# A change to a kernel

A Trainium2 kernel in Tile. Each change is traced through the code before it is run; then its result is given, and at the end why.

## The inputs

From the reference program:

~~~python
D_MODEL = 1024
BATCH = 1
SEQ = 256
DEPTH = 2
GRID_W = 64
CTX_LEN = 256
D_FF = 2816
FFN_RES = 0.5
N_MOD = 9
EPS = 1e-6
CONV_CH = 512
CONV_GROUPS = 8
CONV_WIDTH = 31
NA_HEADS = 8
NA_HEAD_DIM = 64
NA_WIDTH = NA_HEADS * NA_HEAD_DIM
NA_WIN_R = 8
NA_WIN_C = 16
EVEN_IN = 2 * CONV_CH + 3 * NA_WIDTH
MIX_WIDTH = CONV_CH + NA_WIDTH
SC_WIDTH = D_MODEL
SC_CONV = 3
N_EVEN = (DEPTH + 1) // 2
N_ODD = DEPTH // 2
kernel_name = "hybrid_conformer_natten_shortconv_dit"
_first_inputs = setup_inputs
_narrow_inputs = setup_inputs
~~~

The reference program's inputs, by name, type and shape:

~~~text
x: float32 [1, 256, 1024]
c: float32 [1, 1024]
ctx: float32 [1, 256, 1024]
c_ctx: float32 [1024]
w_mod: float32 [2, 1024, 9216]
b_mod: float32 [2, 9216]
norm_g: float32 [2, 6, 1024]
ff1_w_gu: float32 [2, 1024, 5632]
ff1_w_down: float32 [2, 2816, 1024]
ff2_w_gu: float32 [2, 1024, 5632]
ff2_w_down: float32 [2, 2816, 1024]
ev_w_in: float32 [1, 1024, 2560]
ev_w_out: float32 [1, 1024, 1024]
ev_dw_w: float32 [1, 31, 512]
ev_dw_b: float32 [1, 512]
ev_ln_g: float32 [1, 512]
ev_ln_b: float32 [1, 512]
ev_rpb: float32 [1, 8, 15, 31]
od_w_in: float32 [1, 1024, 3072]
od_conv_w: float32 [1, 3, 1024]
od_w_out: float32 [1, 1024, 1024]
~~~

## The kernel

This version passes the check below. Parts that the changes do not touch are left out, as marked.

~~~python
from contextlib import ExitStack
import numpy as np
import concourse.bass as bass
import concourse.tile as tile
from concourse import mybir
from concourse.masks import make_identity
from concourse._compat import with_exitstack
F32 = mybir.dt.float32
F32R = mybir.dt.float32r
BF16 = mybir.dt.bfloat16
AF = mybir.ActivationFunctionType
ALU = mybir.AluOpType
AX = mybir.AxisListType
P = 128
D = 1024
KD = D // P
S = 256
DFF = 2816
NF = DFF // P
CONV = 512
CT = CONV // P
TAPS = 31
PADT = TAPS // 2
HEADS = 8
DH = 64
GRID_W = 64
ROWS = S // GRID_W
WIN_R = 8
WIN_C = 16
EPS = 1e-6
NEG = -1e30
NTILE = 16
CHUNK = NTILE * P
SPLIT = 4
PIECE = CHUNK // SPLIT
_FLOW = [
    ("ff1_0", 33), ("ev_in", 10), ("ev_out", 4), ("ff2_0", 33),
    ("ff1_1", 33), ("od_in", 12), ("od_out", 4), ("ff2_1", 33),
]
NMODB = 128
HEAD = 3
TAIL = 6
MOD_PE = (0, 1, 2, 4, 6)
PARTS0 = (4, 4, 4, 5, 5)
EV_ORDER = (6, 4, 5, 0, 1, 2, 3, 7)
EV_TAIL = 4
RING = 12
LEAD = 6
DEEP = 22
BACK = 1.2
RAW = CHUNK // 2
@with_exitstack
def hybrid_kernel(ctx: ExitStack, tc: tile.TileContext, xT, ctxT, xtok, crow, smalls, wmoda, wmodb, wflow, bias,
                  out):
    nc = tc.nc
    const = ctx.enter_context(tc.tile_pool(name="const", bufs=1))
    big = ctx.enter_context(tc.tile_pool(name="big", bufs=1))
    wraw = ctx.enter_context(tc.tile_pool(name="wraw", bufs=4))
    dram = ctx.enter_context(tc.tile_pool(name="rows", bufs=1, space=bass.MemoryType.DRAM))
    work = ctx.enter_context(tc.tile_pool(name="work", bufs=2))
    small = ctx.enter_context(tc.tile_pool(name="small", bufs=4))
    psum = ctx.enter_context(tc.tile_pool(name="psum", bufs=1, space=bass.MemoryType.PSUM))
    pin = [False]
    clk = {"pe": 0.0, "dv": 0.0, "ac": 0.0}
    def cols(ap):
        n = 1
        for v in ap.shape[1:]:
            n *= v
        return n
    def cost_pe(nm, a, kw):
        x = kw["rhs"] if "rhs" in kw else a[1]
        n = cols(x) if nm == "matmul" else P
        d = max(n / 2400 + 0.013, 0.112)
        if nm == "matmul" and x.dtype == F32:
            d = 4 * n / 2400
        clk["pe"] += d
    def cost_dv(nm, a, kw):
        o = kw["out"] if "out" in kw else a[0]
        n = cols(a[1]) if nm == "tensor_reduce" else cols(o)
        clk["dv"] = max(clk["dv"], clk["pe"]) + (0.2 if nm == "scalar_tensor_tensor" and n > 8 else 0.15) + n / 930             + (0.14 if "accum_out" in kw else 0)
    def cost_ac(nm, a, kw):
        clk["ac"] = max(clk["ac"], clk["pe"]) + 0.2 + n_ac(a, kw) / 1200 + (0.2 if "accum_out" in kw else 0)
    def n_ac(a, kw):
        return cols(kw["out"] if "out" in kw else a[0])
    class Engine:
        def __init__(self, eng, cost=None):
            self.eng, self.cost = eng, cost
        def __getattr__(self, nm):
            f = getattr(self.eng, nm)
            def call(*a, **kw):
                ins = f(*a, **kw)
                if pin[0]:
                    tc.keep_in_program_order(ins)
                    if self.cost:
                        self.cost(nm, a, kw)
                return ins
            return call
    PE, DV, AC = Engine(nc.tensor, cost_pe), Engine(nc.vector, cost_dv), Engine(nc.scalar, cost_ac)
    PO, SY = Engine(nc.gpsimd), Engine(nc.sync)
    tasks = []
    filler = [None]
    def both():
        return max(clk["dv"], clk["ac"])
    def spawn(gen, urgent=False):
        tasks.append([clk["pe"], len(tasks), gen, urgent])
    def tick():
        while tasks:
            due = [x for x in tasks if x[0] <= clk["pe"]]
            if not due:
                break
            x = min(due, key=lambda x: x[0])
            r = next(x[2], None)
            if r is None:
                tasks.remove(x)
            else:
                x[0] = max(r, clk["pe"] + 0.01)
        while filler[0] and filler[0]():
            pass
    def need(cond):
        for _ in range(5000):
            if cond():
                return
            clk["pe"] = max(clk["pe"], min(x[0] for x in tasks))
            tick()
        raise AssertionError("a task that waits for what never comes")
    rot = {}
    def bank(kind):
        n = rot.get(kind, 0)
        rot[kind] = n + 1
        tag = f"P{n % 6}" if kind == "mm" else f"P{6 + n % 2}"
        return psum.tile([P, 512], F32, name=kind, tag=tag)
    free = [f"P{n}" for n in (6, 7)]
    held = {}
    def take(name="mm"):
        need(lambda: free)
        tag = free.pop(0)
        ps = psum.tile([P, 512], F32, name=name, tag=tag)
        held[id(ps)] = (tag, ps)
        return ps
    def give(*ps):
        for b in ps:
            free.append(held.pop(id(b))[0])
    sm_in = const.tile([P, 416], F32, name="sm_in")
    nc.sync.dma_start(out=sm_in, in_=smalls)
    crow_t = work.tile([4, 512], F32, name="gs")
    nc.sync.dma_start(out=crow_t, in_=crow)
    cut = {}
    o = 0
    for nm, n in (("cc", 16), ("bm", 144), ("g", 96), ("dw", 124), ("dv", 12), ("ow", 24)):
        cut[nm] = sm_in[:, o:o + n]
        o += n
    cc = cut["cc"].rearrange("p (k v) -> p k v", v=2)
    bm = cut["bm"].rearrange("p (l c k) -> p l c k", l=2, k=KD)
    g = cut["g"].rearrange("p (l c k) -> p l c k", l=2, k=KD)
    dw = cut["dw"].rearrange("p (c d) -> p c d", d=TAPS)
    dv = cut["dv"].rearrange("p (n c) -> p n c", c=CT)
    ow = cut["ow"].rearrange("p (n c) -> p n c", c=KD)
    mean = const.tile([P, P], F32, name="mean")
    nc.vector.memset(mean, 1.0 / D)
    ident = const.tile([P, P], F32, name="ident")
    make_identity(nc, ident)
    nhalf = const.tile([P, 8], F32, name="nhalf")
    nc.vector.memset(nhalf, -0.5)
    cst = big.tile([P, KD, 32], F32, name="cst", tag="F")
    nc.vector.memset(cst, 0.0)
    nc.scalar.activation(cst[:, :, 0:2], cc, AF.Silu)
    sel = const.tile([P, 32], F32, name="sel")
    nc.vector.tensor_reduce(sel, ident.rearrange("p (g m) -> p m g", m=32), axis=AX.X, op=ALU.add)
    cb = const.tile([P, 2, D], F32, name="cb")
    cbf = cb.rearrange("p v d -> p (v d)")
    for n in range(4):
        ps = bank("mm")
        nc.tensor.matmul(ps, lhsT=ident[0:4, n:n + 1].to_broadcast([4, P]), rhs=crow_t, start=True, stop=True)
        nc.scalar.activation(cbf[:, n * 512:(n + 1) * 512], ps, AF.Silu)
    def page(name, n, shape=None, dt=F32):
        return big.tile(shape or [P, D], dt, name=name, tag=n)
    xlc = [page("xlc", f"Y{n}", [P, 2, 512]) for n in range(4)]
    mraw = const.tile([P, 2, 2, 9, KD], F32, name="mrw")
    junk = const.tile([P, D], BF16, name="junk")
    ajunk = const.tile([P, D], BF16, name="ajunk")
    def mod_dot(row, l, v, ch, j):
        DV.scalar_tensor_tensor(junk, row, 1.0, cb[:, v, :], op0=ALU.mult, op1=ALU.mult,
                                accum_out=mraw[:, l, v, ch, j:j + 1])
    mod_list = [(0, ch, (0, 1), j) for ch in (2, 3, 4) for j in range(KD)]
    mod_list += [(0, ch, (0,), j) for ch in (5, 6, 7, 8) for j in range(KD)]
    mod_list += [(1, ch, (0,), j) for ch in range(9) for j in range(KD)]
    mods = {"next": 0, "turn": 0, "here": [], "end": 0, "slots": ()}
    def mod_load():
        n = mods["next"]
        if n < mods["end"]:
            mods["next"] = n + 1
            cur = page("mr", mods["slots"][mods["turn"] % len(mods["slots"])])
            mods["turn"] += 1
            PO.dma_start(out=cur, in_=wmodb[n])
            l, ch, conds, j = mod_list[n]
            mods["here"].append([cur, l, ch, list(conds), j])
    def mod_begin(n, slots):
        assert not mods["here"]
        mods.update(end=min(mods["next"] + n, len(mod_list)), slots=slots, turn=0)
        for _ in slots:
            mod_load()
    def bg(n):
        for _ in range(n):
            if not mods["here"]:
                return
            cur, l, ch, conds, j = mods["here"][0]
            mod_dot(cur, l, conds.pop(0), ch, j)
            if not conds:
                mods["here"].pop(0)
                mod_load()
    def mod_pre(l, v, k):
        a = const.tile([P, KD], F32, name=f"a{l}{v}{k}")
        b = const.tile([P, KD], F32, name=f"b{l}{v}{k}")
        t = small.tile([P, KD], F32, name="mt")
        DV.tensor_add(t, mraw[:, l, v, 3 * k + 1, :], bm[:, l, 3 * k + 1, :])
        DV.scalar_tensor_tensor(a, t, 1.0, g[:, l, 2 * k, :], op0=ALU.add, op1=ALU.mult)
        DV.tensor_add(b, mraw[:, l, v, 3 * k, :], bm[:, l, 3 * k, :])
        return a, b
    def mod_post(l, v, k, res):
        p = const.tile([P, KD], F32, name=f"p{l}{v}{k}")
        t = small.tile([P, KD], F32, name="mt")
        DV.tensor_add(t, mraw[:, l, v, 3 * k + 2, :], bm[:, l, 3 * k + 2, :])
        DV.scalar_tensor_tensor(p, t, res, g[:, l, 2 * k + 1, :], op0=ALU.mult, op1=ALU.mult)
        return p
    def stash(vecs, name, then):
        n = KD * len(vecs)
        both_ = small.tile([P, 3 * KD], F32, name="vecs", bufs=1)
# ... lines 228 to 232 left out
        turned_ = work.tile([P, S], F32, name="full")[:, :P]
        AC.copy(turned_[:n, :], pt[:n, :P])
        give(pt)
        flat = dram.tile([n, P], F32, name=f"row{name}")
        PO.dma_start(out=flat, in_=turned_[:n, :])
        yield clk["pe"] + 6
        then(flat)
    def row_of(flat, i, slot):
        row = page("pr", slot)
        PO.dma_start(out=row, in_=flat[i * KD:(i + 1) * KD, :].rearrange("k p -> (k p)").partition_broadcast(P))
        return row
    def rows(vecs, name, slots_):
        out_ = []
        spawn(stash(vecs, name, lambda flat: out_.extend(row_of(flat, i, slot) for i, slot in enumerate(slots_))))
        return out_
# ... lines 248 to 254 left out
    PIECES = total * SPLIT
    slots = [f"R{n}" for n in range(RING)]
    casts, owner, lent = {}, {}, {}
    feedst = {"done": 0, "cast": 0, "at": 0, "hold": None, "auto": 0}
    def load(m):
        if m < 2 * total and m not in raws:
            raws[m] = wraw.tile([P, RAW], F32, name="wr")
            SY.dma_start(out=raws[m], in_=wflow[m // 2][:, m % 2 * RAW:(m % 2 + 1) * RAW])
# ... lines 263 to 284 left out
    def feed(n):
        f = feedst
        got = False
        while f["done"] < min(n, PIECES):
# ... lines 289 to 292 left out
            f["done"] = e + 1
            clk["dv"] = max(clk["dv"], casts[e])
            DV.tensor_sub(chunks[e][:, 1, :], raws[e // 2][:, e % 2 * PIECE:(e % 2 + 1) * PIECE],
                          chunks[e][:, 0, :].bitcast(F32))
            got = True
        return got
    def wtile(name, i, w=1):
        p, o = divmod(offs[name] * NTILE + i, NTILE // SPLIT)
        f = feedst
        f["at"] = p
        feed(p + max(1, f["auto"]))
        assert p < f["done"], (name, i)
        tick()
        return chunks[p][:, 0, o * P:(o + w) * P], chunks[p][:, 1, o * P:(o + w) * P]
    def gap(e, d):
        t = max(clk[e], clk["pe"])
        return clk[e] < clk["pe"] + BACK and not any(t < x[0] < t + d - 0.2 and x[3] for x in tasks)
    def more(lead=20):
        f = feedst
        if f["cast"] > f["done"] and f["done"] < f["at"] + lead and gap("dv", 0.69)                 and casts[f["done"]] < max(clk["dv"], clk["pe"]) + 0.1:
            return feed(f["done"] + 1)
        return f["cast"] < min(f["done"] + 2, f["at"] + lead + 1) and gap("ac", 0.62) and cast(f["cast"] + 1)
    def mm3(ps, w, xh, xlo, start, stop, check=False):
        wh, wl = w
        PE.matmul(ps, lhsT=wh, rhs=xh, start=start, stop=False, skip_group_check=check)
        PE.matmul(ps, lhsT=wh, rhs=xlo, start=False, stop=False, skip_group_check=check)
        PE.matmul(ps, lhsT=wl, rhs=xh, start=False, stop=stop, skip_group_check=check)
    def tok(ps, nt):
        return ps.rearrange("p (t n) -> p t n", n=P)[:, :nt, 0]
    def power(s, nt):
        r = small.tile([P, 2], F32, name="rr")
        nc.gpsimd.tensor_tensor(r, s, nhalf[:, :nt], op=ALU.pow)
        return r
    def spread(r, nt):
        bc = bank("bc")
        for t in range(nt):
            nc.tensor.matmul(bc[:, t * P:(t + 1) * P], lhsT=r[:, t:t + 1].to_broadcast([P, P]), rhs=ident,
                             start=True, stop=True)
        return bc
    def rstd(ss):
        u = small.tile([P, 1], F32, name="uu")
        if ss.shape[1] == 1:
            DV.tensor_scalar(u, ss, EPS, None, op0=ALU.add)
        else:
            DV.scalar_tensor_tensor(u, ss[:, 0:1], EPS, ss[:, 1:2], op0=ALU.add, op1=ALU.add)
        r = small.tile([P, 1], F32, name="rr1")
        PO.tensor_tensor(r, u, nhalf[:, :1], op=ALU.pow)
        return r
    POW = 1.2
    def square(ss, n, y):
        AC.activation(ajunk[:, :y.shape[1]], y, AF.Square, scale=1.0 / 32, accum_out=ss[:, n:n + 1])
    half = lambda n: slice(n * 512, (n + 1) * 512)
    def update(yw, r, x, out_t=None):
        s2 = small.tile([P, 2], F32, name="s2")
        for n in range(2):
            DV.scalar_tensor_tensor(x[:, half(n)], yw[:, half(n)], r, x[:, half(n)], op0=ALU.mult, op1=ALU.add)
            if out_t is None:
                clk["ac"] = both()
                square(s2, n, x[:, half(n)])
            else:
                SY.dma_start(out=out_t[:, half(n)], in_=x[:, half(n)])
        return s2
    def rows3(ps, src, k, ts, w, start, stop):
        wh, wl = w
        PE.matmul(ps, lhsT=src[:, 0, ts], rhs=wh, start=start, stop=False)
        PE.matmul(ps, lhsT=src[:, 0, ts], rhs=wl, start=False, stop=False)
        PE.matmul(ps, lhsT=src[:, 1, ts], rhs=wh, start=False, stop=stop)
    TS = (slice(0, P), slice(P, 2 * P))
    def kpages(name):
        return [page(name, f"A{n}", [P, 2, 2, S], F32R) for n in range(4)]
    def at_k(pages_, k):
        return pages_[k // 2][:, :, k % 2, :]
    class Out:
        def __init__(self, name, base, src, K, tail, rows_, out_t=None, fill=None, lend=("A0", "A1", "A2", "A3", "M1", "M2", "M3")):
            self.rows, self.out_t = rows_, out_t
            self.ready = [0, 0]
            self.h = None
            first = (offs[name] * NTILE + base + (K - tail) * KD) // 4
            w = lambda k, n: wtile(name, base + (k * KD + n * 4 if k < K - tail else
                                                 (K - tail) * KD + (n * tail + k - K + tail) * 4), 4)
            lent.update({first + n: tag for n, tag in enumerate(lend)})
            self.y = y = [[take() for _ in range(2)] for _ in range(2)]
            self.yw = [page("yw", f"Y{t}") for t in range(2)]
            for k in range(K - tail):
                feedst.update(hold=(offs[name] * NTILE + base + k * KD) // 4, auto=max(feedst["auto"], min(DEEP, DEEP + 1 - K + tail + k)))
                for t in range(2):
                    for n in range(2):
                        rows3(y[t][n], src(k), k, TS[t], w(k, n), k == 0, False)
            feedst["hold"] = first
            filler[0] = fill or more
            need(lambda: self.rows)
            self.filled, self.mark = [0, 0], 0
            for t in range(2):
                spawn(self.chain(t), True)
                for n in range(2):
                    for k in range(K - tail, K):
                        rows3(y[t][n], src(k), k, TS[t], w(k, n), False, k == K - 1)
                    self.filled[t] = n + 1
                feedst.update(hold=None, auto=0, at=first)
            if out_t is None:
                self.h = kpages("hin")
            else:
                need(lambda: not tasks)
        def chain(self, t):
            y, yw, x, ss = self.y[t], self.yw[t], xt[t], small.tile([P, 2], F32, name="ss")
            for n in range(2):
                while self.filled[t] <= n or self.mark < t:
                    yield clk["pe"] + 0.2
                square(ss, n, y[n])
                clk["dv"] = both()
                DV.tensor_mul(yw[:, half(n)], y[n], self.rows[0][:, half(n)])
                give(y[n])
                yield both() + 0.1
            r = rstd(ss)
            if self.out_t is not None:
                self.mark = 1
            yield clk["dv"] + POW
            s2 = update(yw, r, x, self.out_t and self.out_t[t])
            if self.out_t is not None:
                return
            a, b = self.rows[1:]
            for n in range(2):
                DV.tensor_mul(yw[:, half(n)], x[:, half(n)], a[:, half(n)])
            self.mark = 1
            yield both() + 0.1
            r = rstd(s2)
            yield clk["dv"] + POW
            for c0, c1 in ((0, 2), (2, 4), (4, 8)):
                c = slice(c0 * P, c1 * P)
                DV.scalar_tensor_tensor(yw[:, c], yw[:, c], r, b[:, c], op0=ALU.mult, op1=ALU.add)
            yield clk["dv"] - 1.1
            while self.h is None:
                yield clk["pe"] + 0.3
            for c0, c1 in ((0, 2), (2, 4), (4, 8)):
                while len(free) < (2 if c0 == 0 else 1):
                    yield clk["pe"] + 0.2
                pts = [take("bc")] if c0 != 2 else pts[1:]
                if c0 == 0:
                    pts.append(take("bc"))
                pt = pts[0]
                for p, e0, e1 in ((pts[0], 0, 2), (pts[1], 2, 4)) if c0 == 0 else ((pt, 4, 8),) if c0 == 4 else ():
                    for k in range(e0, e1):
                        PE.transpose(p[:, (k - e0) * P:(k - e0 + 1) * P], yw[:, k * P:(k + 1) * P], ident)
                pv = pt[:, :(c1 - c0) * P].rearrange("p (q t) -> p q t", t=P)
                for c in range(c0, c1, 2):
                    pg = self.h[c // 2][:, :, :, TS[t]]
                    AC.copy(pg[:, 0], pv[:, c - c0:c - c0 + 2, :])
                    casts[-1 - c] = clk["ac"]
                for c in range(c0, c1, 2):
                    pg = self.h[c // 2][:, :, :, TS[t]]
                    clk["dv"] = max(clk["dv"], casts[-1 - c])
                    DV.tensor_sub(pg[:, 1], pv[:, c - c0:c - c0 + 2, :], pg[:, 0].bitcast(F32))
                give(pt)
                self.ready[t] = c1
                if c0 == 2:
                    yield clk["pe"] + 0.3
        def head(self, name, t):
            first = offs[name] * SPLIT
            feedst.update(hold=None if t else first, at=first)
            p4, p2 = take(), take()
            h = self.h
            for k in range(0, KD, 2):
                need(lambda: self.ready[t] >= k + 2)
                for i in range(2):
                    rows3(p4, at_k(h, k + i), k, TS[t], wtile(name, 6 * k + 4 * i, 4), k + i == 0, k + i == KD - 1)
# ... lines 458 to 461 left out
    def steady():
        filler[0] = None
        feedst["auto"] = LEAD
    def gate_up(dst_h, dst_l, pg, pu, T):
        s = work.tile([P, 512], F32, name="gs")
        AC.activation(s[:, :T], pg, AF.Silu)
        h = work.tile([P, 512], F32, name="gh")
        DV.tensor_mul(h[:, :T], s[:, :T], pu)
        AC.copy(dst_h, h[:, :T])
        DV.tensor_sub(dst_l, h[:, :T], dst_h.bitcast(F32))
    def lat_mid():
        B = big.tile([P, 2, 8, S], F32R, name="Hb", tag="B")
        C = big.tile([P, 2, 6, S], F32R, name="Hc", tag="C")
        Dd = big.tile([P, 2, 6, S], F32R, name="Hd", tag="D")
        Fb = big.tile([P, 2, 2, S], F32R, name="Hf", tag="F")
        def H(f):
            for t, n in ((C, 6), (Dd, 6), (B, 8), (Fb, 2)):
                if f < n:
                    return t[:, :, f, :]
                f -= n
        return H, C
    def half_step(prev, name, l, k, nmod, twice, pre, out_t=None):
        H, C = lat_mid()
        heads = []
        def head_mm(t):
            p4, p2 = prev.head(name, t)
            s = work.tile([P, 512], F32, name="gs")
            h = work.tile([P, 512], F32, name="gh")
            AC.activation(s[:, :S], p4[:, :S], AF.Silu)
            DV.tensor_mul(h[:, :S], s[:, :S], p4[:, S:])
            AC.activation(s[:, S:S + P], p2[:, :P], AF.Silu)
            DV.tensor_mul(h[:, S:S + P], s[:, S:S + P], p2[:, P:S])
            give(p4, p2)
            heads.append(h)
        def head_turn(t):
            pt = take("bc")
            for f in range(HEAD):
                PE.transpose(pt[:, f * P:(f + 1) * P], heads[t][:, f * P:(f + 1) * P], ident)
            pv = pt.rearrange("p (f t) -> p f t", t=P)[:, :HEAD, :]
            AC.copy(C[:, 0, 0:HEAD, TS[t]], pv)
            DV.tensor_sub(C[:, 1, 0:HEAD, TS[t]], pv, C[:, 0, 0:HEAD, TS[t]].bitcast(F32))
            give(pt)
# ... lines 504 to 528 left out
    def load_mod(j):
        if j % 4 > 1:
            wm[j] = wme[2 * (j % 2):2 * (j % 2) + 2]
        else:
            wm[j] = [page("mr", f"M{j % 2 * 2 + u}") for u in range(2)]
        for u in range(2):
            nc.sync.dma_start(out=wm[j][u], in_=wmoda[j][:, u * D:(u + 1) * D])
# ... lines 536 to 543 left out
    bm1 = const.tile([P, KD], F32, name="bm1")
    nc.vector.tensor_scalar(bm1, bm[:, 0, 1, :], 1.0, None, op0=ALU.add)
    shift_scale = {}
    def mod_tile(j):
        aj = small.tile([P, 2], F32, name="aj")
        bj = small.tile([P, 2], F32, name="bj")
        if j in MOD_PE:
# ... lines 551 to 555 left out
            rows = work.tile([P, S], F32, name="full")
# ... lines 557 to 569 left out
    def mod_h(j):
        aj, bj = shift_scale[j]
        xn = work.tile([P, 512], F32, name="gh")
        nc.vector.tensor_mul(xn, xlc[j // 2][:, j % 2, :], rb)
        for v in range(2):
            nc.scalar.activation(xn[:, v * S:(v + 1) * S], xn[:, v * S:(v + 1) * S], AF.Identity,
                                 scale=aj[:, v:v + 1], bias=bj[:, v:v + 1])
        nc.scalar.copy(hh(j), xn)
        nc.vector.tensor_sub(hl[:, j, :], xn, hh(j).bitcast(F32))
    sxx = []
    st = bank("bc")
    HK = KD // 2
    for v in range(2):
        sq = big.tile([P, KD, S], F32, name="sq0", tag="C" if v == 0 else "D")
# ... lines 584 to 593 left out
        s = const.tile([P, 2], F32, name=f"sx{v}")
        nc.vector.tensor_scalar(s, tok(st, 4)[:, 2 * v:2 * v + 2], EPS, None, op0=ALU.add)
        sxx.append(s)
    rb = work.tile([P, 512], F32, name="gs")
# ... lines 598 to 603 left out
    hl = big.tile([P, KD, 512], F32R, name="hl0", tag="B")
# ... lines 605 to 629 left out
    ev_vec = []
    def chain0(t):
# ... lines 632 to 635 left out
        ss = small.tile([P, 2], F32, name="ss")
# ... lines 637 to 641 left out
        r = rstd(ss[:, 0:1])
        yield clk["dv"] + POW
        s2 = update(y, r, x)
        yield both() + 0.1
        r = rstd(s2)
        yield clk["dv"] + POW
        for n in range(4):
            if n % 2 == 0:
                AC.activation(y[:, half(n // 2)], x[:, half(n // 2)], AF.Copy, scale=r)
                yield clk["ac"] + 0.1
            while not free:
                yield clk["pe"] + 0.2
            pt = take("bc")
            for q in range(2):
                PE.transpose(pt[:, q * P:(q + 1) * P], y[:, n * S + q * P:n * S + (q + 1) * P], ident)
            full = work.tile([P, S], F32, name="xn", bufs=3)
            for q in range(2):
                k = 2 * n + q
                AC.activation(full[:, q * P:(q + 1) * P], pt[:, q * P:(q + 1) * P], AF.Identity,
                              scale=a[:, k:k + 1], bias=b[:, k:k + 1])
            give(pt)
            clk["ac"] = both()
            fv = full.rearrange("p (q t) -> p q t", t=P)
            pg = hs[t // 2][n][:, :, :, TS[t % 2]]
            AC.copy(pg[:, 0], fv)
            clk["dv"] = both()
            DV.tensor_sub(pg[:, 1], fv, pg[:, 0].bitcast(F32))
            kq[t] = 2 * n + 2
    for pi, nf in enumerate(parts):
        last = pi == len(parts) - 1
        Hh0 = big.tile([P, 6, 512], F32R, name="Hh0", tag="C")
        Hl0 = big.tile([P, 6, 512], F32R, name="Hl0", tag="D")
        for f in range(nf):
            if pi == 0 and f < 3:
                pg, pu = grp[f]
            else:
                pg, pu = take(), take()
                for gu, ps in ((0, pg), (1, pu)):
                    for k in range(KD):
# ... lines 681 to 684 left out
            gate_up(Hh0[:, f, :], Hl0[:, f, :], pg, pu, 512)
            give(pg, pu)
            if last and f == 2:
                bg(100)
                prow = rows([mod_post(0, v, 0, 0.5) for v in range(2)], "p00", ("M0", "M1"))
            if last and f == 3:
                spawn(stash([mod_post(0, 0, 1, 1.0), *mod_pre(0, 0, 2)], "ev", ev_vec.append))
        base += nf * 16
        if last:
            pre = [mod_pre(0, v, 1) for v in range(2)]
            hla = kpages("hla")
            hcb = big.tile([P, 2, KD, S], F32R, name="hct", tag="B")
# ... lines 697 to 699 left out
        for t in range(4):
            ts = slice(t * P, (t + 1) * P)
            if t == 3:
                feedst.update(hold=None, at=feedst["hold"])
            if last and t:
                feedst["auto"] = 2
            y = [take() for _ in range(2)]
            for n in range(2):
                for k in range(nf):
                    wh, wl = wtile("ff1_0", base + (n * nf + k) * 4, 4)
                    PE.matmul(y[n], lhsT=Hh0[:, k, ts], rhs=wh, start=k == 0, stop=False)
                    PE.matmul(y[n], lhsT=Hh0[:, k, ts], rhs=wl, start=False, stop=False)
                    PE.matmul(y[n], lhsT=Hl0[:, k, ts], rhs=wh, start=False, stop=k == nf - 1)
                c = half(n)
                if pi == 0:
                    AC.copy(yp[t][:, c], y[n])
                else:
                    DV.tensor_add(yp[t][:, c], y[n], yp[t][:, c])
                give(y[n])
            if not last and t:
                bg(2)
            if last:
                spawn(chain0(t))
        base += KD * nf
    PADW = S + 2 * PADT
    bufC = big.tile([P, 3072], F32, name="bufC", tag="C")
    bufD = big.tile([P, 3072], F32, name="bufD", tag="D")
    qT = bufC[:, 0:CT * S].rearrange("p (c t) -> p c t", t=S)
    kT = bufC[:, CT * S:CT * S + CT * 512].rearrange("p (c t) -> p c t", t=512)
    vv = bufD[:, 0:2048].rearrange("p (c t) -> p c t", t=512)
    acc = bufD[:, 2048:3072].rearrange("p (c t) -> p c t", t=S)
    avs = [big.tile([P, n, PADW], F32, name="av", tag=tag) for n, tag in ((3, "F"), (1, "R12"))]
    av = [avs[i // 3][:, i % 3, :] for i in range(CT)]
    dvh = const.tile([P, 2, CT], F32, name="dvh")
    DV.tensor_scalar(dvh, dv[:, 1:3, :], 0.5, None, op0=ALU.mult)
    dwh = const.tile([P, CT, TAPS], F32, name="dwh")
    DV.tensor_scalar(dwh, dw, 0.5, None, op0=ALU.mult)
    def pad(x):
        DV.memset(x[:, :, 0:PADT], 0.0)
        DV.memset(x[:, :, PADT + S:], 0.0)
    for a2 in avs:
        pad(a2)
    st_ = {"av": 0, "conv": set(), "q": 0, "k": 0, "v": 0, "begun": 0, "done": 0, "turned": 0, "pv": 0}
    mixed = set()
    pages = {}
    def mix(k):
        m = k // 2
        if m not in pages:
            pages[m] = page("mix", ("X2", "X3", "M1", "A3")[m], [P, 2, 2, S], F32R)
        return pages[m][:, :, k % 2, :]
    def taps():
        for i in range(CT):
            for d in range(TAPS):
                while st_["av"] <= i:
                    yield False
                src = av[i][:, d:d + S]
                if d == 0:
                    DV.tensor_scalar(acc[:, i, :], src, dwh[:, i, 0:1], dv[:, 0, i:i + 1],
                                     op0=ALU.mult, op1=ALU.add)
                else:
                    DV.scalar_tensor_tensor(acc[:, i, :], src, dwh[:, i, d:d + 1], acc[:, i, :],
                                            op0=ALU.mult, op1=ALU.add)
                yield True
            st_["conv"].add(i)
    tap = taps()
    def mixer_fill():
        return more(5) or (clk["dv"] < clk["pe"] + BACK and next(tap, False)) or more()
    turned = lambda: min(kq) == KD
    late = {}
    def mixer_pages():
        if not late:
            late["pTs"] = [page("pTs", f"Y{m}", [P, 4, S]) for m in range(2)]
            dgb = page("dgb", "Y2")
            late["dgs"] = dgb[:, 0:512].rearrange("p (n t) -> p n t", t=P)
            late["blk"] = dgb[:, 512:640]
            late["vc"] = page("vc", "Y3", [P, CT, S])
            DV.memset(late["blk"], 0.0)
            for q in range(2):
                DV.memset(late["blk"][q * DH:(q + 1) * DH, q * DH:(q + 1) * DH], 1.0 / DH)
    normed = set()
    def groups():
        for n in range(CT):
            while not (st_["conv"] - normed) or not turned():
                yield clk["pe"] + 0.5
            i = min(st_["conv"] - normed)
            normed.add(i)
            yield both() + 0.2
            mixer_pages()
            blk, vc = late["blk"], late["vc"]
            while not free:
                yield clk["pe"] + 0.2
            ps = take()
            mu, sv = ps[:, :S], ps[:, S:]
            PE.matmul(mu, lhsT=blk, rhs=acc[:, i, :], start=True, stop=True)
            yield clk["pe"] + 0.3
            DV.tensor_sub(vc[:, i, :], acc[:, i, :], mu)
            sq = work.tile([P, S], F32, name="xn", bufs=3)
            clk["ac"] = both()
            AC.activation(sq, vc[:, i, :], AF.Square)
            yield clk["ac"] + 0.1
            for t in range(2):
                PE.matmul(sv[:, t * P:(t + 1) * P], lhsT=sq[:, t * P:(t + 1) * P], rhs=blk, start=True, stop=True)
            yield clk["pe"] + 0.3
            s4 = small.tile([P, 2, 2], F32, name="s4")
            DV.tensor_scalar(s4, sv.rearrange("p (t g n) -> p t g n", t=2, g=2)[:, :, :, 0], EPS, None, op0=ALU.add)
            rv = small.tile([P, 2, 2], F32, name="rv")
            PO.tensor_tensor(rv, s4, nhalf[:, :4].rearrange("p (t g) -> p t g", g=2), op=ALU.pow)
            yield clk["dv"] + POW
            for t in range(2):
                for q in range(2):
                    PE.matmul(mu[q * DH:(q + 1) * DH, t * P:(t + 1) * P], lhsT=rv[:, t, q:q + 1].to_broadcast([P, DH]),
                              rhs=ident, start=True, stop=True)
            yield clk["pe"] + 0.3
            vn = work.tile([P, S], F32, name="xn", bufs=3)
            DV.tensor_mul(vn, vc[:, i, :], mu)
            give(ps)
            clk["ac"] = both()
            hv = work.tile([P, S], F32, name="xn", bufs=3)
            AC.activation(hv, vn, AF.Identity, scale=dvh[:, 0, i:i + 1], bias=dvh[:, 1, i:i + 1])
            th = work.tile([P, S], F32, name="full")
            AC.activation(th, hv, AF.Tanh)
            yield clk["ac"] + 0.1
            ya = work.tile([P, S], F32, name="full")
            DV.scalar_tensor_tensor(ya, th, 1.0, hv, op0=ALU.add, op1=ALU.mult)
            m = mix(i)
            clk["ac"] = both()
            AC.copy(m[:, 0, :], ya)
            clk["dv"] = both()
            DV.tensor_sub(m[:, 1, :], ya, m[:, 0, :].bitcast(F32))
            mixed.add(i)
    bts = {}
    ev_rows = []
    def unit(n):
        i, t = divmod(n, 2)
        while i not in bts or st_["k"] <= i or st_["begun"] < n or st_["done"] < n - 1 or len(free) < 2:
            yield clk["pe"] + 0.2
        st_["begun"] = n + 1
        ps = [take() for _ in range(2)]
        for m in range(2):
            r = slice(m * DH, (m + 1) * DH)
            PE.matmul(ps[m], lhsT=qT[r, i, t * P:(t + 1) * P], rhs=kT[r, i, :], start=True, stop=True)
        yield clk["pe"] - 0.5
        att = []
        for m in range(2):
            mn = small.tile([P, 2], F32, name="mx")
            DV.tensor_reduce(mn[:, 0:1], ps[m][:, S:], axis=AX.X, op=ALU.min)
            DV.tensor_tensor_reduce(out=ps[m][:, :S], in0=ps[m][:, :S], in1=bts[i][:, m, t, :], scale=1.0,
                                    scalar=mn[:, 0:1], op0=ALU.add, op1=ALU.min, accum_out=mn[:, 1:2])
            pr = work.tile([P, 512], F32, name="gs" if m else "gh")
            sm = small.tile([P, 1], F32, name="sm")
            clk["ac"] = both()
            AC.activation(pr, ps[m], AF.Exp, scale=-1.0, bias=mn[:, 1:2], accum_out=sm)
            give(ps[m])
            att.append((pr, sm))
        if t == 1 and i + 1 < CT:
            spawn(bias_load(i + 1))
        if t == 1 and i >= 2:
            ev_rows.append(row_of(ev_vec[0], i - 1, f"M{i}"))
        yield clk["ac"] + 0.1
        for m in range(2):
            rc = small.tile([P, 1], F32, name="rc")
            DV.reciprocal(rc, att[m][1])
            clk["ac"] = both()
            AC.activation(late["dgs"][:, (2 * t + m) % 4, :], ident, AF.Copy, scale=rc)
        yield clk["ac"] + 0.1
        while len(free) < 2:
            yield clk["pe"] + 0.2
        pts = []
        for m in range(2):
            pt = take("bc")
            for kt in range(4):
                PE.matmul(pt[:, kt * P:(kt + 1) * P], lhsT=att[m][0][:, kt * P:(kt + 1) * P],
                          rhs=late["dgs"][:, (2 * t + m) % 4, :], start=True, stop=True)
            pts.append(pt)
        while st_["pv"] < i or st_["turned"] < n:
            yield clk["pe"] + 0.2
        for m in range(2):
            AC.copy(late["pTs"][m][:, :, t * P:(t + 1) * P], pts[m].rearrange("p (k q) -> p k q", q=P))
            give(pts[m])
        st_["turned"] = n + 1
        st_["done"] = n + 1
        if t == 0:
            return
        yield clk["ac"] + 0.1
        while not free or st_["v"] < 4 or (i >= 2 and st_["k"] < CT):
            yield clk["pe"] + 0.2
        po = take()
        for kt in range(4):
            for m in range(2):
                h = 2 * i + m
                PE.matmul(po[m * DH:(m + 1) * DH, :S], lhsT=vv[:, kt, h * DH:(h + 1) * DH],
                          rhs=late["pTs"][m][:, kt, :], start=(kt == 0), stop=(kt == 3))
        st_["pv"] = i + 1
        yield clk["pe"] + 0.3
        m = mix(CT + i)
        AC.copy(m[:, 0, :], po[:, :S])
        clk["dv"] = both()
        DV.tensor_sub(m[:, 1, :], po[:, :S], m[:, 0, :].bitcast(F32))
        give(po)
        mixed.add(CT + i)
    def bias_load(i):
        bt = page("bt", f"M{2 + i % 2}", [P, 2, 2, S])
        PO.dma_start(out=bt, in_=bias[i])
        yield clk["pe"] + 7
        for m in range(2):
            PO.tensor_scalar(bt[:, m], bt[:, m], -1.0, None, op0=ALU.mult)
            yield clk["pe"] + 1
        bts[i] = bt
    filler[0] = mixer_fill
    spawn(groups())
    for i in range(CT):
        ps = take()
        for u in range(2):
            for k in range(KD):
                need(lambda: min(kq[:2]) > k)
                mm3(ps[:, u * S:(u + 1) * S], wtile("ev_in", (i * 2 + u) * KD + k), at_k(hla, k)[:, 0], at_k(hla, k)[:, 1],
                    k == 0, k == KD - 1)
        th = work.tile([P, S], F32, name="full")
        AC.activation(th, ps[:, S:], AF.Tanh, scale=0.5)
        DV.scalar_tensor_tensor(av[i][:, PADT:PADT + S], th, 1.0, ps[:, :S], op0=ALU.add, op1=ALU.mult)
        give(ps)
        st_["av"] = i + 1
    for i in range(CT):
        ps = take()
        for k in range(KD):
            mm3(ps[:, :S], wtile("ev_in", 64 + i * KD + k), at_k(hla, k)[:, 0], at_k(hla, k)[:, 1], k == 0, k == KD - 1)
        AC.mul(qT[:, i, :], ps[:, :S], -DH ** -0.5)
        give(ps)
    spawn(bias_load(0))
    for t in range(4):
        ps = take()
        for k in range(KD):
            need(lambda: kq[t] > k)
            if t == 0 and k == 0:
                feedst["hold"] = (offs["ev_in"] * NTILE + 96) // 4
            if t == 3 and k == 0:
                feedst.update(hold=None, at=feedst["hold"])
            rows3(ps, at_k(hs[t // 2], k), k, TS[t % 2], wtile("ev_in", 96 + 4 * k, 4), k == 0, k == KD - 1)
        AC.copy(vv[:, t, :], ps)
        give(ps)
        st_["v"] = t + 1
    need(turned)
    mixer_pages()
    for n in range(2 * CT):
        spawn(unit(n))
    for i in range(CT):
        ps = take()
        for k in range(KD):
            for v in range(2):
                mm3(ps[:, v * S:(v + 1) * S], wtile("ev_in", 128 + i * KD + k), at_k(hs[v], k)[:, 0], at_k(hs[v], k)[:, 1],
                    k == 0 and v == 0, k == KD - 1, True)
        AC.copy(kT[:, i, :], ps)
        give(ps)
        st_["k"] = i + 1
    ev_rows.insert(0, row_of(ev_vec[0], 0, "M0"))
    def src(k):
        need(lambda: EV_ORDER[k] in mixed)
        return mix(EV_ORDER[k])
    post = Out("ev_out", 0, src, KD, EV_TAIL, ev_rows, None, mixer_fill, ("A0", "A1", "A2"))
    slots[:0] = ["X2", "X3", "R12"]
    post = half_step(post, "ff2_0", 0, 2, 19, (), (1, 0))
    post = half_step(post, "ff1_1", 1, 0, 19, (), (1, 1))
    zp = big.tile([P, KD, S + 2], F32, name="zp", tag="B")
    DV.memset(zp[:, :, 0:1], 0.0)
    DV.memset(zp[:, :, S + 1:], 0.0)
    mixo = [big.tile([P, 2, KD // 2, S], F32R, name=f"mixo{n}", tag="CD"[n]) for n in range(2)]
    mx = lambda j: mixo[j // 4][:, :, j % 4, :]
    def short_conv(j, pbv, pcv=None, pxv=None):
        if pcv is not None:
            cs = work.tile([P, S], F32, name="full")
            AC.copy(cs, pcv)
            DV.tensor_mul(zp[:, j, 1:S + 1], cs, pxv)
        o = work.tile([P, S], F32, name="xn", bufs=3)
        DV.tensor_scalar(o, zp[:, j, 0:S], ow[:, 0, j:j + 1], None, op0=ALU.mult)
        for d in (1, 2):
            DV.scalar_tensor_tensor(o, zp[:, j, d:d + S], ow[:, d, j:j + 1], o, op0=ALU.mult, op1=ALU.add)
        y = work.tile([P, S], F32, name="xn", bufs=3)
        DV.tensor_mul(y, o, pbv)
        AC.copy(mx(j)[:, 0, :], y)
        DV.tensor_sub(mx(j)[:, 1, :], y, mx(j)[:, 0, :].bitcast(F32))
    bT = page("bT", "F", [P, 2, S])
    heads = []
    def od_head(t):
        p4, p2 = post.head("od_in", t)
        cx = p4.rearrange("p (j u t) -> p j u t", u=2, t=P)
        z = work.tile([P, 512], F32, name="gh")
        zv = z[:, :S].rearrange("p (j t) -> p j t", t=P)
        cs = work.tile([P, 512], F32, name="gs")
        cv = cs[:, :S].rearrange("p (j t) -> p j t", t=P)
        AC.copy(cv, cx[:, :, 0, :])
        DV.tensor_mul(zv, cv, cx[:, :, 1, :])
        AC.copy(z[:, S:], p2[:, :S])
        give(p4, p2)
        heads.append(z)
    def od_turn(t):
        pt = take("bc")
        for f in range(4):
            PE.transpose(pt[:, f * P:(f + 1) * P], heads[t][:, f * P:(f + 1) * P], ident)
        pv = pt.rearrange("p (f t) -> p f t", t=P)
        AC.copy(zp[:, 0:2, 1 + t * P:1 + (t + 1) * P], pv[:, 0:2, :])
        AC.copy(bT[:, :, TS[t]], pv[:, 2:4, :])
        give(pt)
    for t in range(2):
        od_head(t)
# ... lines 1004 to 1006 left out
    for j in range(2, KD):
        feedst["auto"] = LEAD + max(0, j - 3) * 2
        pcx, pb = take(), take()
        dst = (pcx[:, :S], pcx[:, S:], pb[:, :S])
        for u, ps in enumerate(dst):
# ... lines 1012 to 1018 left out
        short_conv(j, dst[2], dst[0], dst[1])
        give(pcx, pb)
        bg(1)
        if j == 4:
            bg(100)
            od_rows = rows([mod_post(1, 0, 1, 1.0), *mod_pre(1, 0, 2)], "od", ("M0", "Y2", "Y3"))
    post = Out("od_out", 0, mx, KD, TAIL, od_rows)
    half_step(post, "ff2_1", 1, 2, 8, (), None, out)
def _wtiles(w, order):
    return [w[k * P:(k + 1) * P, n * P:(n + 1) * P] for n, k in order]
def _pack(tiles):
    n = len(tiles) // NTILE
    a = np.stack([np.asarray(t) for t in tiles]).reshape(n, NTILE, P, P)
    return np.ascontiguousarray(a.transpose(0, 2, 1, 3)).reshape(n, P, CHUNK)
def _head(four, two):
    return [(n, k + i) for k in range(0, KD, 2) for c in (four, two) for i in range(2) for n in c]
def _tail(ks, tail):
    ks = list(ks)
    return ([(j, k) for k in ks[:-tail] for j in range(KD)]
            + [(4 * n + j, k) for n in range(2) for k in ks[-tail:] for j in range(4)])
def _ffn_tiles(gu, down, parts):
    out, f0 = [], 0
    for nf in parts:
        for f in range(f0, f0 + nf):
            if f == 0 and len(parts) == 1:
                out += _wtiles(gu, _head((0, 1, NF, NF + 1), (2, NF + 2)))
            elif f == 0:
# ... lines 1046 to 1069 left out
    rows = first.transpose(3, 4, 2, 0, 1).reshape(KD, P, 2 * D)
    a["wmoda"] = np.stack([cols[j] if j in MOD_PE else rows[j] for j in range(KD)])
    rows = np.concatenate([wm[0][:, 16 * P:].T, wm[1].T], axis=0)
# ... lines 1073 to 1091 left out
def _bias(rpb):
    kr = min(WIN_R, ROWS)
    r, w = np.divmod(np.arange(S), GRID_W)
    rs = np.clip(r - kr // 2, 0, ROWS - kr)
    cs = np.clip(w - WIN_C // 2, 0, GRID_W - WIN_C)
    inside = ((r[None] >= rs[:, None]) & (r[None] < rs[:, None] + kr)
              & (w[None] >= cs[:, None]) & (w[None] < cs[:, None] + WIN_C))
    q, k = np.nonzero(inside)
    b = np.full((HEADS, S, S), NEG, dtype=rpb.dtype)
    b[:, q, k] = rpb[:, r[k] - r[q] + WIN_R - 1, w[k] - w[q] + WIN_C - 1]
    return np.ascontiguousarray(b.reshape(4, 2, 2, P, S).transpose(0, 3, 1, 2, 4))
_INS = ["xT", "ctxT", "xtok", "crow", "small", "wmoda", "wmodb", "wflow", "bias"]
def kernel(**inputs):
# ... lines 1105 to 1109 left out
    for name in _INS:
        arr = np.ascontiguousarray(host[name])
        arrays[f"in_{name}"] = arr
        args.append(nc.dram_tensor(f"in_{name}", arr.shape, mybir.dt.from_np(arr.dtype), kind="ExternalInput").ap())
    args.append(nc.dram_tensor("out", (2, P, D), F32, kind="ExternalOutput").ap())
# ... lines 1115 to 1120 left out
~~~

## The check

Each version is built for the chip and then run in the instruction-level simulator with its race detector on. The run must end, and the outputs must be finite and agree with the reference within bounds. A version can fail by a data race, a semaphore race, a deadlock, NaN or inf, wrong values, a read of memory that it has not written, or a refusal by the build. The simulator fills memory that was never written with NaN and refuses most reads of bytes that still belong to an earlier tile. Tile gives a tile its slot at its first write; tiles of one tag take their slots in the order in which the code first writes them, while other ready work may be reordered; a deadlock over slots is found when the kernel is built.

## Change 1, to the kernel above

~~~diff
--- before.py
+++ after.py
@@ -42,7 +42,7 @@
 TAIL = 6
 MOD_PE = (0, 1, 2, 4, 6)
 PARTS0 = (4, 4, 4, 5, 5)
-EV_ORDER = (6, 4, 5, 0, 1, 2, 3, 7)
+EV_ORDER = (6, 4, 5, 1, 0, 2, 3, 7)
 EV_TAIL = 4
 RING = 12
 LEAD = 6
@@ -99,6 +99,7 @@
     PO, SY = Engine(nc.gpsimd), Engine(nc.sync)
     tasks = []
     filler = [None]
+    idle_pe = [None]
     def both():
         return max(clk["dv"], clk["ac"])
     def spawn(gen, urgent=False):
@@ -120,6 +121,9 @@
         for _ in range(5000):
             if cond():
                 return
+            if idle_pe[0] and min(x[0] for x in tasks) > clk["pe"] + 0.3 and idle_pe[0]():
+                tick()
+                continue
             clk["pe"] = max(clk["pe"], min(x[0] for x in tasks))
             tick()
         raise AssertionError("a task that waits for what never comes")
@@ -380,7 +384,7 @@
                         rows3(y[t][n], src(k), k, TS[t], w(k, n), k == 0, False)
             feedst["hold"] = first
             filler[0] = fill or more
-            need(lambda: self.rows)
+            need(lambda: len(self.rows) == (1 if out_t else 3))
             self.filled, self.mark = [0, 0], 0
             for t in range(2):
                 spawn(self.chain(t), True)
@@ -728,8 +732,8 @@
     kT = bufC[:, CT * S:CT * S + CT * 512].rearrange("p (c t) -> p c t", t=512)
     vv = bufD[:, 0:2048].rearrange("p (c t) -> p c t", t=512)
     acc = bufD[:, 2048:3072].rearrange("p (c t) -> p c t", t=S)
-    avs = [big.tile([P, n, PADW], F32, name="av", tag=tag) for n, tag in ((3, "F"), (1, "R12"))]
-    av = [avs[i // 3][:, i % 3, :] for i in range(CT)]
+    avs = [big.tile([P, n, PADW], F32, name="av", tag=tag) for n, tag in ((3, "F"), (1, "M0"))]
+    av = [avs[1][:, 0, :]] + [avs[0][:, i, :] for i in range(3)]
     dvh = const.tile([P, 2, CT], F32, name="dvh")
     DV.tensor_scalar(dvh, dv[:, 1:3, :], 0.5, None, op0=ALU.mult)
     dwh = const.tile([P, CT, TAPS], F32, name="dwh")
@@ -748,7 +752,7 @@
             pages[m] = page("mix", ("X2", "X3", "M1", "A3")[m], [P, 2, 2, S], F32R)
         return pages[m][:, :, k % 2, :]
     def taps():
-        for i in range(CT):
+        for i in range(1, CT):
             for d in range(TAPS):
                 while st_["av"] <= i:
                     yield False
@@ -761,6 +765,27 @@
                                             op0=ALU.mult, op1=ALU.add)
                 yield True
             st_["conv"].add(i)
+    diag = big.tile([P, 8, P], F32, name="diag", tag="R12")
+    laid = []
+    def lay():
+        d = len(laid)
+        if d < TAPS:
+            PO.tensor_scalar(diag[:, d % 8, :], ident, dwh[:, 0, d:d + 1], None, op0=ALU.mult)
+            laid.append(max(laid[-1] if laid else 0, clk["pe"]) + 0.8)
+    def taps_pe():
+        for _ in range(8):
+            lay()
+        ps = take()
+        for d in range(TAPS):
+            while laid[d] > clk["pe"]:
+                yield False
+            PE.matmul(ps[:, :S], lhsT=diag[:, d % 8, :], rhs=av[0][:, d:d + S], start=d == 0, stop=d == TAPS - 1)
+            lay()
+            yield True
+        AC.activation(acc[:, 0, :], ps[:, :S], AF.Identity, bias=dv[:, 0, 0:1])
+        give(ps)
+        st_["conv"].add(0)
+    tap_pe = taps_pe()
     tap = taps()
     def mixer_fill():
         return more(5) or (clk["dv"] < clk["pe"] + BACK and next(tap, False)) or more()
@@ -950,8 +975,13 @@
                     k == 0 and v == 0, k == KD - 1, True)
         AC.copy(kT[:, i, :], ps)
         give(ps)
+        idle_pe[0] = lambda: next(tap_pe, False)
         st_["k"] = i + 1
-    ev_rows.insert(0, row_of(ev_vec[0], 0, "M0"))
+    def first_row():
+        while 0 not in st_["conv"] or len(ev_rows) < 2:
+            yield clk["pe"] + 0.5
+        ev_rows.insert(0, row_of(ev_vec[0], 0, "M0"))
+    spawn(first_row())
     def src(k):
         need(lambda: EV_ORDER[k] in mixed)
         return mix(EV_ORDER[k])
~~~

### Trace

1. The diff by hunks.
   - `EV_ORDER` exchanges entries 3 and 4: channel 1 now comes before channel 0.
   - `idle_pe` is a new one-entry hook.
   - `need` calls the hook when every task is more than 0.3 away.
   - `Out` now waits for a row count of 1 or 3 instead of any row.
   - `avs[1]`, `[P,1,286]`, moves from tag `R12` to `M0`, and `av[0]` becomes that tile.
   - `taps` runs over channels 1 to 3.
   - `diag [P,8,P]` is a new tile on tag `R12`, with `lay` (GpSimd) and `taps_pe` (TensorE, one taken bank, then ScalarE into `acc[:, 0, :]`).
   - The hook is set in the `kT` loop.
   - The row on `M0` is now requested by a task, `first_row`.

2. Space. `M0` already holds `[P, D]` F32 pages of 4096 bytes; `av[0]` needs 286*4 = 1144. `diag` is 8*128*4 = 4096 bytes on `R12`. That tag later serves as a weight slot through `slots[:0] = ["X2", "X3", "R12"]`, and a piece there is 2*512*4 = 4096 bytes. No slot grows.

3. Index mapping. `av = [avs[1][:, 0, :]] + [avs[0][:, i, :] for i in range(3)]` gives four entries, and `ev_in` writes `av[i][:, PADT:PADT + S]` for i = 0..3. `pad(a2)` zeroes columns 0..14 and 271..285 of both tiles. Every column that a tap reads, d..d+255 with d up to 30, lies within 0..285 and is written.

4. Does `M0` still belong to `prow[0]` when `pad` first writes `av[0]`? `prow` takes `("M0", "M1")`, and `pad` runs after the last `spawn(chain0(t))` with no tick between, so `chain0(3)` is traced wholly after `pad`. If it read `M0`, the VectorE memset would wait on a later VectorE read, a deadlock. The two rows are `mod_post(0, v, ...)` for v = 0, 1, with the second on `M1`. Token blocks 2 and 3 are the context half by `hs[t // 2]`, which would use v = 1. The lines of `chain0` that name the row are left out. For blocks 0 and 1, `chain0(1)` is spawned before the 2*5*3 matmuls of t = 2 and again t = 3, each `wtile` ticking, so its early reads are traced before `pad`. What is printed shows no conflict.

5. Later use of `M0`. The next tile there is `row_of(ev_vec[0], 0, "M0")`. `first_row` holds it until `0 not in st_["conv"]` is false, and `st_["conv"].add(0)` follows all 31 matmuls on `av[0]`. So all readers of `av[0]` are traced before the DMA that replaces it, and Tile orders that DMA after them.

6. `diag` by hand. Eight `lay()` calls write slots 0..7 for taps 0..7. Trip d = 0 multiplies by slot 0, then `lay()` writes tap 8 into slot 0. Trip d = 15 reads slot 7, then writes tap 23 there. Trip d = 22 reads slot 6 and writes tap 30; from d = 23 `if d < TAPS` stops laying. Trip d = 30 reads slot 6, which holds tap 30. `laid[d]` always exists. Each rewrite follows its reader in program order, so the tracked dependency covers the reuse.

7. Operands. `lay` takes SBUF `ident` and an SBUF `[P,1]` slice of `dwh`, writing SBUF, so GpSimd does not touch PSUM, which the Trainium skill's PSUM page forbids it. Each core reads its own partitions. The matmul has F32 on both sides, 256 columns, 1 KiB in a 2 KiB bank. `ident` is zero off the diagonal and `av` finite, so each output row m is the sum of `dwh[m,0,d]*av[m,d+t]`. The ScalarE line adds `dv[:, 0, 0:1]`, the bias that `taps` used. The arithmetic matches the old channel 0.

8. Accumulation over interruptions. `taps_pe` yields between matmuls, and other groups run meanwhile. Does another `start=True` clear this bank? The PSUM page of the Trainium skill says a first matmul clears only the bank that it writes. `take()` removes the tag from `free`, and `give(ps)` comes after the ScalarE read, so no other group gets that bank.

9. Re-entry. `taps_pe` calls `take()`, which calls `need`, which may call `next(tap_pe)` on a running generator and raise. This needs `free` to be empty at the first call. The hook fires only if all tasks are beyond pe + 0.3. Units waiting for banks or turns poll at pe + 0.2, and a unit holding `ps` yields `clk["pe"] - 0.5`; while holding `po` it yields exactly pe + 0.3, which is not greater. So the first call comes with no unit holding a bank. `Out` then has four and `groups` at most one. The printed `free` starts with two tags, while `Out` alone needs four, so it is extended later; eight physical banks would leave three.

10. Does the hook ever run to the end? Once units finish, `groups` and `first_row` poll every 0.5. If aligned, the distance is 0.5 and the hook fires; if their offset lay between 0.2 and 0.3 it would not, and `need` would exhaust its 5000 trips. Each fired matmul advances `clk["pe"]` by 4*256/2400 = 0.43, and the non-polling yields of `groups` move the offset, so lock-in is narrow. When `laid[d] > clk["pe"]` yields False, `need` advances the clock, so that wait ends.

11. Rows. `first_row` also waits for `len(ev_rows) < 2` to end; units with i = 2 and 3 append rows 1 and 2, then row 0 goes in at index 0. Length 3 meets `len(self.rows) == (1 if out_t else 3)`, and the order is post, a, b. `od_rows` has one post and two pre vectors, so 3. The lists in `half_step` are left out; `pre` of `None` with `out` fits one row.

12. Order of mixing. `src(3)` now needs channel 1, which `taps` does first. Channel 0 at k = 4 is in the tail, after the row wait, which itself implies conv 0. `groups` chooses `min(st_["conv"] - normed)`, so four channels still get done once each. Page `X2` holds channels 0 and 1 in separate slices, and the late write of slice 0 does not disturb slice 1.

13. `R12` handover: weight pieces enter it only after `slots[:0]`, which follows `Out`, which cannot pass without row 0 and hence all `diag` reads. That closes it.

14. Weighing. The riskiest new access is the `M0` write by `pad`, closed by the `("M0", "M1")` split and the block order, with part of `chain0` unseen. The polling offset of step 10 is a lesser doubt. No certain fault was found, so the forecast is that the version passes.

Verdict before the run: it passes the check (chance of passing: 77 in 100).

### Result

The version passed the check.

## Why change 1 passed

A near version deadlocked:

~~~text
DeadlockException: Deadlock detected!
Tile wr_4486 (needed by I-4487, InstDMACopy from kernel.py::91) is waiting for a slot of tag 'wr' (without tag= or offset=, a tile's tag is its name) of pool 'wraw' (bufs=4); all of that tag's slots are held by wr_3929, wr_4114, wr_4281, wr_4393.
Tile pr_4370 (needed by I-4371, InstDMACopy from kernel.py::91) is waiting for a slot of tag 'M0' of pool 'big' (bufs=1); all of that tag's slots are held by av_3160.
Tile mm_4462 (needed by I-4463, InstMatmult from kernel.py::91) is waiting for a slot of tag 'P6' of pool 'psum' (bufs=1); all of that tag's slots are held by mm_4428.
[cut]
~~~

From that version to this one:

~~~diff
--- before.py
+++ after.py
@@ -43,5 +43,5 @@
 MOD_PE = (0, 1, 2, 4, 6)
 PARTS0 = (4, 4, 4, 5, 5)
-EV_ORDER = (6, 4, 5, 0, 1, 2, 3, 7)
+EV_ORDER = (6, 4, 5, 1, 0, 2, 3, 7)
 EV_TAIL = 4
 RING = 12
@@ -385,5 +385,5 @@
             feedst["hold"] = first
             filler[0] = fill or more
-            need(lambda: self.rows)
+            need(lambda: len(self.rows) == (1 if out_t else 3))
             self.filled, self.mark = [0, 0], 0
             for t in range(2):
@@ -978,5 +978,9 @@
         idle_pe[0] = lambda: next(tap_pe, False)
         st_["k"] = i + 1
-    ev_rows.insert(0, row_of(ev_vec[0], 0, "M0"))
+    def first_row():
+        while 0 not in st_["conv"] or len(ev_rows) < 2:
+            yield clk["pe"] + 0.5
+        ev_rows.insert(0, row_of(ev_vec[0], 0, "M0"))
+    spawn(first_row())
     def src(k):
         need(lambda: EV_ORDER[k] in mixed)
~~~

The place most likely to break is tag `M0`, which now holds `av[0]`. The `big` pool has one slot per tag, so the row DMA gets `M0` only after every reader of `av[0]`. The code calls `PO.dma_start`, and pinned instructions keep program order, so the DMA must not precede `taps_pe` work in the code.

The near version called `ev_rows.insert(0, row_of(ev_vec[0], 0, "M0"))` straight after the `kT` loop, while taps could be outstanding. Its message names the pair: `pr_4370` waits for `M0`, held by `av_3160`. Likely, the remaining `lay` instructions stood behind that DMA on GpSimd, and the tap matmuls that read `av[0]` needed them. The waits of `mm_4462` and `wr_4486` are likely consequences.

Here `while 0 not in st_["conv"] or len(ev_rows) < 2` keeps the DMA behind all 31 tap matmuls, since `st_["conv"].add(0)` comes after them. Because rows 1 and 2 can now be in the list before row 0, `len(self.rows) == (1 if out_t else 3)` keeps `Out` from starting its chains on a list whose first entry is not the post row. The deciding rule, slot release together with the pinned program order on GpSimd, comes from the message and the code.

On a chip. No chip run of this version is shown, and a pass in the simulator leaves that open.

The trace in hindsight. Step 5 decided it: "all readers of `av[0]` are traced before the DMA that replaces it". That is the order that the near version lacked. Step 11 closed the row count and order, and step 13 the handover of `R12`.



Step 4 rested on left-out lines of `chain0`, and the clean build settles its doubt about the earlier `M0` row for this version. Step 9 guessed that `free` is extended later. Step 10 left the polling offset open, and the passing run shows that `need` did not exhaust its trips.

To carry over. When a tile is moved to a single-slot tag and its readers are deferred to a task, check that the next tile's first write on that tag is also deferred until the last reader has been issued, above all when that write shares an in-order queue with work the readers need.
